# A change to a kernel

A Trainium2 kernel in Tile for eight cores. Each change is traced through the code before it is run; then its result is given, and at the end why.

## The inputs

From the reference program:

~~~python
D_MODEL = 1024
BATCH = 1
SEQ = 512
DEPTH = 2
N_EVEN = (DEPTH + 1) // 2
N_ODD = DEPTH // 2
ATTN_HEADS = 4
QK_DIM = 64
V_DIM = 2 * QK_DIM
ATTN_WIDTH = ATTN_HEADS * V_DIM
Q_BLOCK = 128
LRU_WIDTH = D_MODEL // 2
LRU_HEADS = 4
LRU_HEAD_DIM = LRU_WIDTH // LRU_HEADS
CONV_WIDTH = 4
LRU_C = 8.0
LRU_MIN_RAD = 0.9
LRU_MAX_RAD = 0.999
Q_COLS = ATTN_HEADS * 2 * QK_DIM
K_COLS = ATTN_HEADS * 2 * QK_DIM
V_COLS = ATTN_WIDTH
IN_COLS = Q_COLS + K_COLS + V_COLS + 2 * LRU_WIDTH
MIX_WIDTH = ATTN_WIDTH + LRU_WIDTH
FOURIER_GROUPS = 4
FOURIER_GROUP_DIM = D_MODEL // FOURIER_GROUPS
D_FF = -(-8 * D_MODEL // (3 * 256)) * 256
EPS = 1e-6
kernel_name = 'hybrid_diffattn_rglru_fnet_encoder'
_drawn_inputs = setup_float32
def setup_float32(seed: int = 0) -> dict:
    key = jax.random.key(0)
    ks = jax.random.split(key, 24)
    f32 = jnp.float32
    D = D_MODEL
    nrm = lambda k, shape, s: jax.random.normal(k, shape, f32) * s
    gain = lambda k, shape: 1.0 + 0.05 * jax.random.normal(k, shape, f32)
    rad2 = jax.random.uniform(ks[20], (N_EVEN, 2, LRU_WIDTH), f32,
                              LRU_MIN_RAD ** 2, LRU_MAX_RAD ** 2)
    a0 = jnp.sqrt(rad2)
    return {
        'x': jax.random.normal(ks[0], (BATCH, SEQ, D), f32),
        'ln_mix_pre': gain(ks[1], (DEPTH, D)),
        'ln_mix_post': gain(ks[2], (DEPTH, D)),
        'ln_ffn_pre': gain(ks[3], (DEPTH, D)),
        'ln_ffn_post': gain(ks[4], (DEPTH, D)),
        'w_in': nrm(ks[5], (N_EVEN, D, IN_COLS), D ** -0.5),
        'w_mix_out': nrm(ks[6], (N_EVEN, MIX_WIDTH, D), MIX_WIDTH ** -0.5),
        'lambda_q1': nrm(ks[7], (N_EVEN, QK_DIM), 0.1),
        'lambda_k1': nrm(ks[8], (N_EVEN, QK_DIM), 0.1),
        'lambda_q2': nrm(ks[9], (N_EVEN, QK_DIM), 0.1),
        'lambda_k2': nrm(ks[10], (N_EVEN, QK_DIM), 0.1),
        'attn_subln': gain(ks[11], (N_EVEN, V_DIM)),
        'conv_w': nrm(ks[12], (N_EVEN, CONV_WIDTH, LRU_WIDTH), CONV_WIDTH ** -0.5),
        'conv_b': nrm(ks[13], (N_EVEN, LRU_WIDTH), 0.01),
        'lru_w_a': nrm(ks[14], (N_EVEN, 2, LRU_HEADS, LRU_HEAD_DIM, LRU_HEAD_DIM), LRU_HEAD_DIM ** -0.5),
        'lru_b_a': nrm(ks[15], (N_EVEN, 2, LRU_WIDTH), 0.01),
        'lru_w_i': nrm(ks[16], (N_EVEN, 2, LRU_HEADS, LRU_HEAD_DIM, LRU_HEAD_DIM), LRU_HEAD_DIM ** -0.5),
        'lru_b_i': nrm(ks[17], (N_EVEN, 2, LRU_WIDTH), 0.01),
        'lru_lambda': jnp.log(a0) - jnp.log1p(-a0),
        'w_fourier_out': nrm(ks[18], (N_ODD, D, D), D ** -0.5),
        'w_ffn_gate': nrm(ks[19], (DEPTH, D, D_FF), D ** -0.5),
        'w_ffn_up': nrm(ks[21], (DEPTH, D, D_FF), D ** -0.5),
        'w_ffn_down': nrm(ks[22], (DEPTH, D_FF, D), D_FF ** -0.5),
    }
def setup_float32(seed=0):
    import zlib
    import numpy as np
    out = dict(_drawn_inputs(seed))
    spreads = {}
    factors = {'lambda_q2': 5.371,
     'lambda_k2': 26.618,
     'lru_b_a': 51.938,
     'lru_b_i': 31.575,
     'lambda_q1': 64.0,
     'lambda_k1': 64.0}
    for name, (base, spread) in spreads.items():
        noise = np.random.default_rng([zlib.crc32(name.encode()), seed]).standard_normal(out[name].shape)
        drawn = base * np.exp(spread * noise) if base else spread * noise
        out[name] = __import__('jax').numpy.asarray(drawn.astype(out[name].dtype))
    for name, factor in factors.items():
        out[name] = (out[name] * factor).astype(out[name].dtype)
    return out
def setup_inputs():
    return {k: jnp.asarray(v).astype(jnp.bfloat16) for k, v in setup_float32(0).items()}
~~~

## The kernel

This version passes the check below.

~~~python
import numpy as np
import ml_dtypes
import concourse.bass as bass
from concourse import mybir
BF = mybir.dt.bfloat16
F32 = mybir.dt.float32
I16 = mybir.dt.int16
ACT = mybir.ActivationFunctionType
OP = mybir.AluOpType
GROUPS = [list(range(8))]
ALL = ("core_a", "core_b", "hbm")
def input_shard_spec():
    return {
        "w_ffn_gate": (None, None, ALL),
        "w_ffn_up": (None, None, ALL),
    }
def _bf(a):
    return np.ascontiguousarray(a).astype(ml_dtypes.bfloat16)
def _tables():
    p = np.arange(128)
    t = {}
    t["c_id"] = _bf(np.eye(128))
    per = np.zeros((8, 128, 131))
    for c in range(8):
        for m in range(128):
            per[c, 64 * (c % 2) + m % 64, m] = 1.0
        per[c, :, 128] = 8.0 * 2.0 ** (-2.0 * (c // 2 + 1))
        per[c, :, 129 + c % 2] = 1.0
    t["c_per"] = _bf(per)
    d = np.arange(256)
    ang = 2 * np.pi * ((d[:, None] * d[None, :]) % 256) / 256.0
    fd = np.zeros((128, 2, 2, 256))
    for c in range(2):
        fd[:, c, 0, :] = np.cos(ang)[128 * c : 128 * c + 128] / 16.0
        fd[:, c, 1, :] = -np.sin(ang)[128 * c : 128 * c + 128] / 16.0
    t["c_fd"] = _bf(fd)
    fs = np.zeros((8, 128, 4, 128))
    for c in range(8):
        s = 64 * c + np.arange(64)
        q = np.arange(4)[None, :]
        tt = 64 * (p[:, None] // 16) + 32 * (q // 2) + 2 * (p[:, None] % 16) + q % 2
        a = 2 * np.pi * ((tt[:, :, None] * s[None, None, :]) % 512) / 512.0
        fs[c, :, :, :64] = np.cos(a) / np.sqrt(512.0)
        fs[c, :, :, 64:] = np.sin(a) / np.sqrt(512.0)
    t["c_fs"] = _bf(fs)
    return t
def kernel(tc, ins, outs):
    nc = tc.nc
    with (
        tc.sbuf_pool(name="const", bufs=1) as cp,
        tc.sbuf_pool(name="wts", bufs=1) as wp,
        tc.sbuf_pool(name="work", bufs=1) as sp,
        tc.psum_pool(name="ps", bufs=1) as pp,
        nc.allow_non_contiguous_dma(reason="small strided parameter loads"),
        nc.allow_low_precision(reason="bf16 activations"),
        tc.manual_schedule(
            engines={
                mybir.EngineType.PE,
                mybir.EngineType.Activation,
                mybir.EngineType.SP,
                mybir.EngineType.DVE,
            }
        ),
    ):
        _emit(tc, nc, ins, outs[0], cp, wp, sp, pp)
def _emit(tc, nc, ins, out, cp, wp, sp, pp):
    act, ve, pe, gp = nc.scalar, nc.vector, nc.tensor, nc.gpsimd
    tab = {k: nc.inline_tensor(v, name=k) for k, v in _tables().items()}
    def bank(k, dt=F32):
        return pp.tile([128, 512] if dt == F32 else [128, 1024], dt, name=f"bk{k}", tag=f"bk{k}")
    def load(o, i):
        return nc.sync.dma_start(out=o, in_=i)
    def sload(o, i):
        return nc.gpsimd.dma_start(out=o, in_=i)
    def table(name):
        act.preload_act_table_set(name)
    def after(later, earlier):
        tc.add_manual_dep(
            later.ins,
            earlier.ins.name,
            mybir.DependencyInfo(mybir.DependencyClass.Sync, mybir.DependencyReason.DATA),
        )
    NLE, EXPS, SILU = "natural_log_exp_and_others", "exp_and_others", "silu_and_others"
    x = ins["x"]
    w_in = ins["w_in"]
    xin = [sp.tile([128, 1024], BF, name=f"xin{i}", tag=f"A{i}") for i in range(4)]
    for i in range(4):
        load(xin[i][:], x[0, 128 * i : 128 * i + 128, :])
    ident = cp.tile([128, 128], BF, name="ident")
    act.dma_start(out=ident[:], in_=tab["c_id"][:, :])
    ident = ident[:]
    rows0 = cp.tile([16, 128], BF, name="rows0")
    act.dma_start(out=rows0[:], in_=ins["ln_mix_pre"][:, :].rearrange("l (c p) -> (l c) p", p=128))
    table(NLE)
    it = sp.tile([128, 896], mybir.dt.int32, name="it", tag="pT")
    gp.iota(it[:], pattern=[[-1, 896]], base=384, channel_multiplier=1)
    wz = cp.tile([128, 512], BF, name="wz")
    ve.memset(wz[:], 0.0)
    rows = cp.tile([8, 128], BF, name="rows")
    rows2 = cp.tile([32, 128], BF, name="rows2")
    ve.memset(rows2[:], 0.0)
    eps = cp.tile([128, 1], F32, name="eps")
    ve.memset(eps[:], 1e-6)
    identf = cp.tile([128, 128], F32, name="identf")
    ones = cp.tile([128, 128], BF, name="ones")
    ve.memset(ones[:], 1.0 / 128.0)
    tiny = cp.tile([128, 1], F32, name="tiny")
    ve.memset(tiny[:], 5.5e-20)
    xr = sp.tile([128, 516], BF, name="xr")
    ve.memset(xr[:], 0.0)
    def warm(n, rhs=None, k=7):
        ps = bank(k)
        for _ in range(n):
            if rhs is None:
                pe.matmul(ps[:], wz[:, 0:128], wz[:], start=True, stop=True)
            else:
                pe.matmul(ps[:, 0 : rhs.shape[-1]], wz[:, 0:128], rhs, start=True, stop=True)
    pid = nc.partition_id()
    head = pid // 2
    par = pid % 2
    def wcol(t, start, n):
        return load(t, w_in[0, :, bass.ds(start, n)].rearrange("(k p) n -> p k n", p=128))
    wxr = wp.tile([128, 8, 128], BF, name="wxr")
    wqk = wp.tile([128, 8, 128], BF, name="wqk")
    wyg = wp.tile([128, 8, 64], BF, name="wyg")
    wv = wp.tile([128, 8, 128], BF, name="wv")
    wcol(wxr[:], head * 128 + 1536, 128)
    wcol(wqk[:, :, 0:64], pid * 64, 64)
    wcol(wqk[:, :, 64:128], pid * 64 + 512, 64)
    wcol(wyg[:], pid * 64 + 2048, 64)
    last_mix = wcol(wv[:], head * 128 + 1024, 128)
    lam4 = cp.tile([128, 4, 64], BF, name="lam4")
    for k, nm in enumerate(("lambda_q1", "lambda_k1", "lambda_q2", "lambda_k2")):
        load(lam4[:, k, :], ins[nm][0:1, :].to_broadcast([128, 64]))
    per = cp.tile([128, 131], BF, name="per")
    sload(rows[0:4, :], ins["conv_w"][0, :, bass.ds(head * 128, 128)])
    for k, nm in ((7, "lru_lambda"), (5, "lru_b_a"), (6, "lru_b_i")):
        sload(
            rows[k : k + 1, :].rearrange("o (d p) -> o d p", d=2),
            ins[nm][0:1, :, bass.ds(pid * 64, 64)],
        )
    sload(rows[4:5, :], ins["conv_b"][0:1, bass.ds(head * 128, 128)])
    sload(per[:], tab["c_per"][bass.ds(pid, 1), :, :].rearrange("o p c -> (o p) c"))
    sel = per[:, 0:128]
    wa = wp.tile([128, 2, 64], BF, name="wa")
    wi = wp.tile([128, 2, 64], BF, name="wi")
    for t, nm in ((wa, "lru_w_a"), (wi, "lru_w_i")):
        src = ins[nm][0, :, :, :, :].rearrange("d h p c -> d (h p) c")
        sload(t[:], src[:, bass.ds(head * 128, 128), bass.ds(par * 64, 64)].rearrange("d p c -> p d c"))
    sload(rows2[0:16, :], ins["ln_ffn_pre"][:, :].rearrange("l (c p) -> (l c) p", p=128))
    sload(rows2[16:17, :], ins["attn_subln"][0:1, :])
    wmo, gpost = {}, {}
    xres = [sp.tile([128, 256], BF, name=f"xres{f}") for f in range(2)]
    for l in range(2):
        for nm in ("ln_mix_post", "ln_ffn_post"):
            gpost[nm, l] = cp.tile([128, 256], BF, name=f"{nm}{l}")
    def load_xres(f, k):
        load(xres[f][32 * k : 32 * k + 32, :], x[0, bass.ds(pid * 64 + 32 * f, 32), 256 * k : 256 * k + 256])
    def load_gpost(nm, l, k):
        load(
            gpost[nm, l][32 * k : 32 * k + 32, :],
            ins[nm][l : l + 1, 256 * k : 256 * k + 256].to_broadcast([32, 256]),
        )
    src = ins["w_mix_out"][0, 512:1024, :].rearrange("(p q) c -> p q c", q=4)
    for q in range(4):
        wmo[4 + q] = wp.tile([128, 1024], BF, name=f"wmo{4 + q}", tag=f"wmo{4 + q}")
        load(wmo[4 + q][:], src[:, q, :])
        load_xres(0, q)
    for h in range(4):
        wmo[h] = wp.tile([128, 1024], BF, name=f"wmo{h}", tag=f"wmo{h}")
        load(wmo[h][:], ins["w_mix_out"][0, 128 * h : 128 * h + 128, :])
        load_xres(1, h)
    wg, wu, wd = {}, {}, {0: {}, 1: {}}
    paced = []
    def pace(ld, dep=None):
        if dep is not None:
            after(ld, dep)
        elif len(paced) >= 4:
            after(ld, paced[-4])
        paced.append(ld)
    def load_gu(l):
        for nm, dct in (("w_ffn_gate", wg), ("w_ffn_up", wu)):
            t = wp.tile([128, 8, 352], BF, name=f"{nm}{l}")
            src = ins[nm][l, :, :].rearrange("(k p) n -> p k n", p=128)
            dct[l] = t
            n = 2 if l == 0 else 4
            for c in range(n):
                cs = slice(8 // n * c, 8 // n * (c + 1))
                ld = load(t[:, cs, :], src[:, cs, :])
                if l == 1:
                    pace(ld)
                elif nm == "w_ffn_gate":
                    for k in range(2):
                        load_gpost("ln_mix_post", 0, 2 * c + k)
    CH = [(t, r) for t in range(3) for r in range(8)]
    def load_down(l, chunks, tag=None, dep=None):
        gated = dep is not None
        for n, (t, r) in enumerate(chunks):
            m = 128 if t < 2 else 96
            tg = tag[n] if tag else f"wd{t}_{r}"
            pool = sp if tg[0] in "AC" else wp
            w = pool.tile([128, 1024], BF, name=f"wd{l}_{t}_{r}", tag=tg)
            ld = load(w[0:m, :], ins["w_ffn_down"][l, 352 * r + 128 * t : 352 * r + 128 * t + m, :])
            if l == 1 or gated:
                pace(ld, dep if n < 3 else None)
            wd[l][t, r] = w
    load_gu(0)
    for n, (nm, l) in enumerate((("ln_ffn_post", 0), ("ln_mix_post", 1), ("ln_ffn_post", 1))):
        for c in range(2):
            load_down(0, CH[2 * n + c : min(5, 2 * n + c + 1)])
            for k in range(2):
                load_gpost(nm, l, 2 * c + k)
    def rsqrt(o, v, scale=1.0, bias=None):
        act.activation(o, v, ACT.Ln, bias=eps[:] if bias is None else bias, scale=scale)
        return act.activation(o, o, ACT.Exp, scale=-0.5)
    hnT = [sp.tile([128, 8, 256], BF, name=f"hnT{h}", tag=f"C{h}") for h in range(2)]
    jka = sp.tile([128, 512], BF, name="jka")
    jkd = sp.tile([128, 512], BF, name="jkd")
    ssq = sp.tile([128, 2, 4], F32, name="ssq")
    r0 = sp.tile([128, 4], F32, name="r0")
    pts = [[bank(2 * h + c, BF) for c in range(2)] for h in range(2)]
    bias = cp.tile([128, 896], F32, name="bias")
    ve.scalar_tensor_tensor(bias[:], it[:], -1.0, it[:], OP.mult, OP.min)
    warm(6)
    def stats(i):
        act.activation(jka[:], xin[i][:, 0:512], ACT.Square, accum_out=ssq[:, 0, i : i + 1])
        ve.tensor_tensor_reduce(
            jkd[:], xin[i][:, 512:1024], xin[i][:, 512:1024], 1.0, 0.0, OP.mult, OP.add, ssq[:, 1, i : i + 1]
        )
    def tpose(i):
        for k in range(8):
            o = 256 * (k % 4) + 128 * (i % 2)
            pe.transpose(pts[i // 2][k // 4][:, o : o + 128], xin[i][:, 128 * k : 128 * k + 128], ident)
    cols0 = cp.tile([128, 16], F32, name="cols0")
    gmix = [cols0[:, 0:8], cols0[:, 8:16]]
    def evac(h):
        for k in range(4):
            act.activation(
                hnT[h][:, k, :], pts[h][0][:, 256 * k : 256 * k + 256], ACT.Copy, scale=gmix[0][:, k : k + 1]
            )
        ve.tensor_tensor(
            hnT[h][:, 4:8, :],
            pts[h][1][:].rearrange("p (k t) -> p k t", k=4),
            gmix[0][:, 4:8].unsqueeze(2).to_broadcast([128, 4, 256]),
            OP.mult,
        )
    stats(0)
    tpose(0)
    pc = bank(7, BF)
    pe.transpose(pc[:, 0:16], rows0[:], ident[0:16, 0:16])
    stats(1)
    ve.tensor_copy(cols0[:], pc[:, 0:16])
    ve.tensor_copy(identf[:], ident)
    tpose(1)
    stats(2)
    evac(0)
    tpose(2)
    tpose(3)
    stats(3)
    ve.tensor_tensor(ssq[:, 0, :], ssq[:, 0, :], ssq[:, 1, :], OP.add)
    rsqrt(r0[:], ssq[:, 0, :], 1.0 / 1024.0)
    evac(1)
    def proj(w, m, ps, h):
        for k in range(8):
            pe.matmul(ps[0:m, 256 * h : 256 * h + 256], w[:, k, :], hnT[h][:, k, :], start=(k == 0), stop=(k == 7))
    ps_xr, ps_qk = bank(4), bank(5)
    proj(wxr, 128, ps_xr, 0)
    ps_b = bank(7)
    for i in range(4):
        pe.matmul(
            ps_b[:, 128 * i : 128 * i + 128],
            r0[:, i : i + 1].to_broadcast([128, 128]),
            identf[:],
            start=True,
            stop=True,
        )
    pc = bank(0, BF)
    pe.transpose(pc[:, 0:8], rows[:], ident[0:8, 0:8])
    proj(wxr, 128, ps_xr, 1)
    proj(wqk, 128, ps_qk, 0)
    rB = sp.tile([128, 512], F32, name="rB", tag="xnA")
    act.activation(rB[:], ps_b[:], ACT.Copy)
    cols = cp.tile([128, 8], F32, name="cols")
    ve.tensor_copy(cols[:], pc[:, 0:8])
    cwf, cbf, lf = cols[:, 0:4], cols[:, 4:5], cols[:, 5:8]
    hb = cp.tile([128, 2], F32, name="hb")
    la = cp.tile([128, 4], F32, name="la")
    ls4 = cp.tile([128, 2], F32, name="ls4")
    ve.tensor_scalar(la[:, 0:1], lf[:, 2:3], 0.0, None, OP.min)
    ve.scalar_tensor_tensor(la[:, 1:2], la[:, 0:1], 2.0, lf[:, 2:3], OP.mult, OP.subtract)
    act.activation(la[:, 1:2], la[:, 1:2], ACT.Exp)
    act.activation(la[:, 1:2], la[:, 1:2], ACT.Ln, bias=1.0)
    table(EXPS)
    diag = cp.tile([128, 4, 128], BF, name="diag")
    ve.tensor_tensor(
        diag[:],
        ident.unsqueeze(1).to_broadcast([128, 4, 128]),
        cwf.unsqueeze(2).to_broadcast([128, 4, 128]),
        OP.mult,
    )
    ve.tensor_tensor(xr[:, 2:514], ps_xr[:], rB[:], OP.mult)
    slope = cp.tile([128, 1], F32, name="slope")
    ve.tensor_copy(slope[:], per[:, 128:129])
    ve.tensor_scalar(bias[:], bias[:], slope[:, 0:1], None, OP.mult)
    ve.tensor_scalar(hb[:], lf[:, 0:2], 0.5, None, OP.mult)
    ve.tensor_sub(ls4[:, 0:1], la[:, 0:1], la[:, 1:2])
    ve.tensor_scalar(ls4[:, 1:2], ls4[:, 0:1], -4.0, None, OP.mult)
    ve.tensor_scalar(ls4[:, 0:1], ls4[:, 0:1], 4.0, None, OP.mult)
    ps_c = bank(6)
    for jj in range(4):
        pe.matmul(ps_c[:], diag[:, jj, :], xr[:, jj : jj + 512], start=(jj == 0), stop=(jj == 3))
    xc = sp.tile([128, 512], BF, name="xc")
    act.activation(xc[:], ps_c[:], ACT.Identity, bias=cbf)
    lt = cp.tile([128, 64], F32, name="lt")
    lv = cp.tile([128, 6], F32, name="lv")
    for k in range(2):
        ve.tensor_tensor_reduce(
            lt[:], lam4[:, 2 * k, :], lam4[:, 2 * k + 1, :], 1.0, 0.0, OP.mult, OP.add, lv[:, k : k + 1]
        )
    act.activation(lv[:, 0:2], lv[:, 0:2], ACT.Exp)
    gp.tensor_tensor(lv[:, 2:3], lv[:, 0:1], lv[:, 1:2], OP.subtract)
    gp.tensor_scalar(lv[:, 2:3], lv[:, 2:3], 0.2, None, OP.add)
    proj(wqk, 128, ps_qk, 1)
    kT = sp.tile([64, 512], BF, name="kT")
    qT = sp.tile([64, 512], BF, name="qT")
    ve.tensor_tensor(kT[:], ps_qk[64:128, :], rB[64:128, :], OP.mult)
    ve.tensor_tensor(qT[:], ps_qk[0:64, :], rB[0:64, :], OP.mult)
    mx = sp.tile([128, 4], F32, name="mx")
    sm = sp.tile([128, 4], F32, name="sm")
    pn, pex, s = {}, {}, {}
    def score(i):
        ps_s = bank(i)
        pe.matmul(ps_s[:], qT[:, 128 * i : 128 * i + 128], kT[:], start=True, stop=True)
        s[i] = sp.tile([128, 512], F32, name=f"s{i}", tag=f"s{i}")
        ve.tensor_tensor_reduce(
            s[i][:], ps_s[:], bias[:, 384 - 128 * i : 896 - 128 * i], 1.0, -3.0e38, OP.add, OP.max, mx[:, i : i + 1]
        )
    def gate(w0, w1, bk):
        ps = bank(bk)
        pe.matmul(ps[0:64, :], w0, xc[:], start=True, stop=True)
        pe.matmul(ps[64:128, :], w1, xc[:, ::-1], start=True, stop=True)
        return ps
    ps_r = gate(wa[:, 0, :], wa[:, 1, :], 4)
    ps_i = gate(wi[:, 0, :], wi[:, 1, :], 7)
    ps_x2 = gate(sel[:, 0:64], sel[:, 64:128], 6)
    tr = sp.tile([128, 512], F32, name="tr")
    ti = sp.tile([128, 512], F32, name="ti")
    av = sp.tile([128, 512], F32, name="av")
    th = sp.tile([128, 512], F32, name="th")
    a2 = sp.tile([128, 512], F32, name="a2")
    y = sp.tile([64, 512], F32, name="y")
    y2 = sp.tile([64, 512], F32, name="y2")
    gl = sp.tile([64, 512], F32, name="gl")
    C = [slice(0, 256), slice(256, 512)]
    act.activation(tr[:], ps_r[:], ACT.Tanh, bias=hb[:, 0:1], scale=0.5)
    act.activation(av[:], tr[:], ACT.Exp, bias=ls4[:, 0:1], scale=ls4[:, 0:1])
    act.activation(th[:], tr[:], ACT.Tanh, bias=ls4[:, 1:2], scale=ls4[:, 1:2])
    act.activation(ti[:], ps_i[:], ACT.Tanh, bias=hb[:, 1:2], scale=0.5)
    for i in range(4):
        score(i)
        if i % 2:
            ve.tensor_scalar(mx[:, i - 1 : i + 1], mx[:, i - 1 : i + 1], -0.125, None, OP.mult)
    ps_yg = bank(5)
    proj(wyg, 64, ps_yg, 0)
    proj(wyg, 64, ps_yg, 1)
    gp.tensor_tensor(a2[:], av[:], av[:], OP.mult)
    ve.tensor_tensor(y[:], ps_yg[0:64, :], rB[0:64, :], OP.mult)
    def softmax_exp(i):
        pex[i] = sp.tile([128, 512], BF, name=f"pe{i}")
        act.activation(
            pex[i][:], s[i][:], ACT.Exp, bias=mx[:, i : i + 1], scale=0.125, accum_out=sm[:, i : i + 1]
        )
    def softmax_norm(i):
        ve.reciprocal(sm[:, i : i + 1], sm[:, i : i + 1])
        pn[i] = sp.tile([128, 512], BF, name=f"pn{i}")
        ve.tensor_scalar(pn[i][:], pex[i][:], sm[:, i : i + 1], None, OP.mult)
    ve.scalar_tensor_tensor(lv[:, 3:4], lv[:, 2:3], -1.0, lv[:, 2:3], OP.mult, OP.max)
    ve.tensor_scalar(lv[:, 3:4], lv[:, 3:4], 1.0, None, OP.max)
    ve.reciprocal(lv[:, 3:4], lv[:, 3:4])
    gp.tensor_tensor(lv[:, 4:5], lv[:, 2:3], per[:, 130:131], OP.mult)
    gp.tensor_tensor(lv[:, 4:5], per[:, 129:130], lv[:, 4:5], OP.subtract)
    gp.tensor_tensor(lv[:, 4:5], lv[:, 4:5], lv[:, 3:4], OP.mult)
    gp.tensor_tensor(lv[:, 5:6], lv[:, 3:4], lv[:, 3:4], OP.mult)
    gp.tensor_scalar(lv[:, 5:6], lv[:, 5:6], 1e-6, None, OP.mult)
    softmax_exp(0)
    softmax_exp(1)
    gp.tensor_scalar(a2[:], a2[:], 1.0, None, OP.add)
    gp.tensor_tensor(th[:], a2[:], th[:], OP.mult)
    softmax_exp(2)
    act.activation(y2[:], y[:], ACT.Square, scale=0.21145920643)
    ps_v = bank(0)
    for i in range(4):
        for k in range(8):
            pe.matmul(
                ps_v[:, 128 * i : 128 * i + 128],
                hnT[i // 2][:, k, 128 * (i % 2) : 128 * (i % 2) + 128],
                wv[:, k, :],
                start=(k == 0),
                stop=(k == 7),
            )
    pc = bank(7, BF)
    pe.transpose(pc[:, 0:32], rows2[:], ident[0:32, 0:32])
    v = sp.tile([128, 4, 128], BF, name="v")
    pT = sp.tile([128, 4, 512], BF, name="pT", tag="pT")
    def p_trans(i):
        pt = bank((1, 2, 3, 4)[i], BF)
        for kc in range(4):
            pe.transpose(pt[:, 128 * kc : 128 * kc + 128], pn[i][:, 128 * kc : 128 * kc + 128], ident)
        return pt
    def p_evac(i, pt):
        ve.tensor_copy(pT[:, :, 128 * i : 128 * i + 128], pt[:, 0:512].rearrange("p (k q) -> p k q", k=4))
    softmax_norm(0)
    pt0 = p_trans(0)
    ve.scalar_tensor_tensor(y2[:], y2[:], 1.0, y[:], OP.add, OP.mult)
    ve.tensor_tensor(
        v[:], ps_v[:].rearrange("p (k q) -> p k q", k=4), r0[:].unsqueeze(2).to_broadcast([128, 4, 128]), OP.mult
    )
    softmax_exp(3)
    act.activation(y2[:], y2[:], ACT.Tanh, scale=0.7978845608028654)
    table(NLE)
    softmax_norm(1)
    pt1 = p_trans(1)
    ve.scalar_tensor_tensor(ti[:], ti[:], 1.0, ps_x2[:], OP.add, OP.mult)
    softmax_norm(2)
    pt2 = p_trans(2)
    p_evac(0, pt0)
    p_evac(1, pt1)
    softmax_norm(3)
    pt3 = p_trans(3)
    gp.tensor_scalar(gl[:], y2[:], 1.0, 0.5, OP.add, OP.mult)
    gp.tensor_tensor(gl[:], gl[:], y[:], OP.mult)
    quad = cp.tile([128, 128], F32, name="quad")
    q32 = cp.tile([128, 32], F32, name="q32")
    gp.tensor_tensor(q32[:], ident[:, 0:32], ident[:, 32:64], OP.add)
    gp.tensor_tensor(q32[:], q32[:], ident[:, 64:96], OP.add)
    gp.tensor_tensor(q32[:], q32[:], ident[:, 96:128], OP.add)
    gp.tensor_scalar(
        quad[:].rearrange("p (k m) -> p k m", k=4),
        q32[:].unsqueeze(1).to_broadcast([128, 4, 32]),
        1.0 / 1024.0,
        None,
        OP.mult,
    )
    sq = sp.tile([128, 512], F32, name="sq", tag="a2")
    hh = sp.tile([128, 512], F32, name="hh", tag="tr")
    for n, c in enumerate(C):
        act.activation(sq[:, c], th[:, c], ACT.Ln, scale=0.25, bias=tiny[:])
        act.activation(sq[:, c], sq[:, c], ACT.Exp, scale=0.5)
    ps_o = bank(5)
    def o_mm(i):
        q = slice(128 * i, 128 * i + 128)
        for kc in range(4):
            pe.matmul(ps_o[:, q], v[:, kc, :], pT[:, kc, q], start=(kc == 0), stop=(kc == 3))
    o_mm(0)
    o_mm(1)
    for i, pt in ((2, pt2), (3, pt3)):
        act.activation(
            pT[:, :, 128 * i : 128 * i + 128], pt[:, 0:512].rearrange("p (k q) -> p k q", k=4), ACT.Copy
        )
        o_mm(i)
    for n, c in enumerate(C):
        gp.tensor_tensor(sq[:, c], sq[:, c], ti[:, c], OP.mult)
        ve.tensor_tensor_scan(
            hh[:, c], av[:, c], sq[:, c], 0.0 if n == 0 else hh[:, 255:256], OP.mult, OP.add
        )
    hs_ = sp.tile([64, 512], F32, name="hs_", tag="ti")
    rsend = sp.tile([64, 8, 64], BF, name="rsend")
    rsf = rsend[:].rearrange("p s f -> p (s f)")
    back = hh[64:128, ::-1]
    for eng, c in ((gp, slice(288, 512)), (ve, slice(0, 288))):
        ve.tensor_tensor(hs_[:, c], hh[0:64, c], back[:, c], OP.add)
        sent = eng.tensor_tensor(rsf[:, c], hs_[:, c], gl[:, c], OP.mult)
    cols2 = cp.tile([128, 32], F32, name="cols2")
    ve.tensor_copy(cols2[:], pc[:, 0:32])
    gffn = [cols2[:, 0:8], cols2[:, 8:16]]
    sg = cp.tile([128, 1], F32, name="sg")
    ve.tensor_scalar(sg[:], cols2[:, 16:17], 0.8, None, OP.mult)
    osend = sp.tile([128, 8, 64], BF, name="osend")
    act.activation(osend[:].rearrange("p s f -> p (s f)"), ps_o[:], ACT.Copy, scale=lv[:, 4:5])
    orecv = sp.tile([128, 8, 64], BF, name="orecv")
    rrecv = sp.tile([128, 4, 64], BF, name="rrecv")
    def exchange(items):
        with tc.collective(replica_groups=GROUPS, shared_outs=[o for o, _, _ in items], sems=len(items)) as cc:
            sems = list(cc.sems)
            for (o, i, kw), rs in zip(items, sems):
                inc = cc.remote_dma_broadcast_einops(o, i, remote_sem=rs, **kw)
                cc.wait_inc(rs, inc, acquire=[o])
    exchange(
        [
            (orecv[:], osend[:], dict(rearrange="R p S f -> S p R f")),
            (rrecv[:], rsend[:], dict(rearrange="R (p q) S f -> S (R p) q f", sizes={"q": 4})),
        ]
    )
    load_down(0, CH[5:14], dep=sent)
    warm(4, k=2)
    ps_0 = bank(1)
    s2 = []
    for f in range(2):
        S0 = sp.tile([128, 1], F32, name=f"S0{f}")
        act.activation(jka[:, 0:256], xres[f][:], ACT.Square, accum_out=S0[:])
        pe.matmul(ps_0[:, f : f + 1], quad[:], S0[:], start=True, stop=True)
        s2.append(sp.tile([128, 1], F32, name=f"s2_in{f}"))
    warm(2, k=2)
    def coltile(ps, lhsT, w, first, last):
        for k in range(4):
            i = pe.matmul(
                ps[32 * k : 32 * k + 32, 0:256], lhsT, w[:, 256 * k : 256 * k + 256], start=first, stop=last
            )
        return i
    ps_m = [bank(6), bank(7)]
    od = sp.tile([128, 4, 64], F32, name="od")
    ov = orecv[:].rearrange("p (h m) f -> p h m f", m=2)
    ve.tensor_tensor(od[:], ov[:, :, 0, :], ov[:, :, 1, :], OP.add)
    osq = sp.tile([128, 256], BF, name="osq")
    act.activation(osq[:], od[:].rearrange("p h f -> p (h f)"), ACT.Square)
    ps_n = bank(3)
    pe.matmul(ps_n[:, 0:256], ones[:], osq[:], start=True, stop=True)
    for k in range(4):
        coltile(ps_m[0], rrecv[:, k, 0:32], wmo[4 + k], k == 0, False)
    orr = sp.tile([128, 256], F32, name="orr")
    rsqrt(orr[:], ps_n[:, 0:256], bias=lv[:, 5:6])
    on = sp.tile([128, 256], BF, name="on")
    ve.scalar_tensor_tensor(on[:], od[:].rearrange("p h f -> p (h f)"), sg[:], orr[:], OP.mult, OP.mult)
    for f in range(2):
        ve.tensor_scalar(s2[f][:], ps_0[:, f : f + 1], 1e-6, None, OP.add)
    for k in range(4):
        i = coltile(ps_m[1], rrecv[:, k, 32:64], wmo[4 + k], k == 0, False)
    for f in range(2):
        for k in range(4):
            coltile(ps_m[f], on[:, 64 * k + 32 * f : 64 * k + 32 * f + 32], wmo[k], False, k == 3)
    class Row:
        def __init__(self, f, ps, g, xold, s2, name, last=False):
            self.f, self.ps, self.g, self.xold, self.s2, self.last = f, ps, g, xold, s2, last
            self.name = f"{name}{f}"
            self.S = sp.tile([128, 4], F32, name="S_" + self.name)
            self.sc = sp.tile([128, 8], F32, name="sc_" + self.name)
            self.r1 = self.sc[:, 0:1]
        def sums(self):
            self.scaled()
            self.products()
        def scaled(self):
            S, f = self.S, self.f
            self.w = w = sp.tile([128, 256], F32, name="w_" + self.name, tag=f"s{2 + f}")
            sq = (jka[:, 0:256], self.ps[:, 0:256], ACT.Square)
            if self.last:
                act.activation(*sq, accum_out=S[:, 0:1])
            ve.tensor_tensor(w[:], self.ps[:, 0:256], self.g[:], OP.mult)
            if not self.last:
                act.activation(*sq, accum_out=S[:, 0:1])
        def products(self):
            S, w = self.S, self.w
            if not self.last:
                for k, (o, m) in enumerate(((self.xold, 2.0), (w, 1.0))):
                    ve.tensor_tensor_reduce(
                        jkd[:, 0:256], w[:], o[:], m, 0.0, OP.mult, OP.add, S[:, 2 + k : 3 + k]
                    )
        def means(self):
            psr, self.psq = bank(2 + 2 * self.f), bank(3 + 2 * self.f)
            pe.matmul(psr[:, 0:1], quad[:], self.S[:, 0:1], start=True, stop=True)
            if not self.last:
                pe.matmul(self.psq[:, 0:2], quad[:], self.S[:, 2:4], start=True, stop=True)
            rsqrt(self.r1, psr[:, 0:1])
        def update(self):
            sc, r1, s2 = self.sc, self.r1, self.s2
            ve.tensor_copy(sc[:, 4:5], self.psq[:, 0:1])
            ve.scalar_tensor_tensor(sc[:, 1:2], self.psq[:, 1:2], r1, sc[:, 4:5], OP.mult, OP.add)
            rsqrt(sc[:, 3:4], sc[:, 1:2], scale=r1, bias=s2)
            self.x = sp.tile([128, 256], F32, name="xn_" + self.name, tag=f"xn{self.name[0:2]}{self.f}")
            ve.scalar_tensor_tensor(self.x[:], self.w[:], r1, self.xold[:], OP.mult, OP.add)
            ve.scalar_tensor_tensor(sc[:, 2:3], sc[:, 1:2], r1, s2, OP.mult, OP.add)
            self.hn = sp.tile([128, 256], BF, name="hn_" + self.name, tag=f"hn{self.f}")
            self.hn_op = ve.tensor_scalar(self.hn[:], self.x[:], sc[:, 3:4], None, OP.mult)
            self.s2new = sc[:, 2:3]
    def gather_T(row, g, l):
        f = row.f
        items, rcv = [], []
        pt = bank(1 if f == 0 else 5, BF)
        for j in range(2):
            pe.transpose(pt[:, 128 * j : 128 * j + 128], row.hn[:, 128 * j : 128 * j + 128], ident)
        for j in range(2):
            snd = sp.tile([128, 4, 32], BF, name=f"snd{l}{f}{j}", tag=f"snd{f}{j}")
            row.sent = ve.tensor_tensor(
                snd[:],
                pt[:, 128 * j : 128 * j + 128].rearrange("p (k f) -> p k f", k=4),
                g.rearrange("p (k j) -> p j k", j=2)[:, j, :].unsqueeze(2).to_broadcast([128, 4, 32]),
                OP.mult,
            )
            rcv.append(sp.tile([128, 8, 4, 32], BF, name=f"rcv{l}{f}{j}", tag=f"rcv{f}{j}"))
            items.append((rcv[j][:], snd[:], dict(repeat="R p k f -> S p R k f")))
        exchange(items)
        return rcv
    M = (128, 128, 96)
    def gate_up(l, f, rcv, hook):
        W = (wg[l], wu[l])
        P = [(j, k) for j in range(2) for k in range(4)]
        h01 = sp.tile([128, 8, 2, 32], BF, name=f"h01_{l}{f}", tag=f"h01_{f}")
        h2 = sp.tile([128, 8, 32], BF, name=f"h2_{l}{f}", tag=f"h2_{f}")
        g01 = sp.tile([128, 8, 2, 32], BF, name=f"g01_{l}{f}", tag=f"g01_{f}")
        g2 = sp.tile([128, 8, 32], BF, name=f"g2_{l}{f}", tag=f"g2_{f}")
        for t in range(3):
            m = M[t]
            ps = [bank(2 * t), bank(2 * t + 1)]
            def mm(kd, n):
                j, k = P[n]
                return pe.matmul(
                    ps[kd][0:m, 0:256],
                    W[kd][:, 2 * k + j, 128 * t : 128 * t + m],
                    rcv[j][:, :, k, :],
                    start=(n == 0),
                    stop=(n == 7),
                )
            for n in range(4):
                for kd in range(2):
                    i = mm(kd, n)
                hook(t, n, i)
            for kd in range(2):
                for n in range(4, 8):
                    i = mm(kd, n)
            hook(t, 7, i)
            sg_ = sp.tile([128, 256], F32, name=f"sg{l}{t}{f}", tag=("s0", "s1", "th")[t])
            act.activation(sg_[0:m, :], ps[0][0:m, 0:256], ACT.Silu)
            ve.tensor_tensor(
                (h01[:, :, t, :] if t < 2 else h2[0:m, :, :]),
                sg_[0:m, :].rearrange("p (s f) -> p s f", s=8),
                ps[1][0:m, 0:256].rearrange("p (s f) -> p s f", s=8),
                OP.mult,
            )
        a2a = dict(rearrange="R p S f -> S p R f")
        exchange(
            [
                (g01[:].rearrange("p s t f -> p s (t f)"), h01[:].rearrange("p s t f -> p s (t f)"), a2a),
                (g2[0:96, :, :], h2[0:96, :, :], a2a),
            ]
        )
        return [g01[:, :, 0, :], g01[:, :, 1, :], g2[0:96, :, :]]
    def down(l, f, hr, hook=None):
        pd = bank(6 + f)
        for n, (t, r) in enumerate(CH):
            i = coltile(pd, hr[t][:, r, :], wd[l][t, r][0 : M[t], :], n == 0, n == 23)
            if hook:
                hook(n, i)
        return pd
    wf = []
    fs = wp.tile([128, 4, 128], BF, name="fs")
    fd = wp.tile([128, 2, 2, 256], BF, name="fd")
    def loads0(i):
        load_down(0, CH[14:], dep=i)
        pace(load(fs[:], tab["c_fs"][bass.ds(pid, 1), :, :, :].rearrange("o p q c -> (o p) q c")))
        pace(load(fd[:], tab["c_fd"][:, :, :, :]))
        for k in range(8):
            t = wp.tile([128, 1024], BF, name=f"wf{k}", tag=f"wmo{k}")
            pace(load(t[:], ins["w_fourier_out"][0, 128 * k : 128 * k + 128, :]))
            wf.append(t)
        load_gu(1)
    def loads1(i):
        load_down(1, CH[8:], dep=i)
    def block(l, ps, g, xold, s2, name, loads):
        A = Row(0, ps[0], g, xold[0], s2[0], name)
        B = Row(1, ps[1], g, xold[1], s2[1], name)
        A.sums()
        A.means()
        B.scaled()
        warm((6, 7)[l], k=0)
        A.update()
        rA = gather_T(A, gffn[l], l)
        loads(A.sent)
        B.products()
        warm(5, k=0)
        B.means()
        B.update()
        table(SILU)
        rB = []
        def hook(t, n, i):
            if (t, n) == (0, 7):
                rB.extend(gather_T(B, gffn[l], l))
        hA = gate_up(l, 0, rA, hook)
        hB = gate_up(l, 1, rB, lambda t, n, i: None)
        table(NLE)
        pA = down(l, 0, hA)
        return A, B, pA, hB
    def after_ffn(l, A, B, pA, hB, last):
        g = gpost["ln_ffn_post", l]
        C = Row(0, pA, g, A.x, A.s2new, f"f{l}", last)
        C.sums()
        pB = down(l, 1, hB, lambda n, i: C.means() if n == (5 if last else 12) else None)
        return C, Row(1, pB, g, B.x, B.s2new, f"f{l}", last)
    A, B, pA, hB = block(0, ps_m, gpost["ln_mix_post", 0], xres, [s2[0][:], s2[1][:]], "m0", loads0)
    fdg = [sp.tile([128, 4, 2, 256], BF, name=f"fdg{h}", tag=f"C{h}") for h in range(2)]
    for k in range(8):
        ve.tensor_scalar(fdg[k // 4][:, k % 4, :, :], fd[:, k % 2, :, :], gmix[1][:, k : k + 1], None, OP.mult)
    A, B = after_ffn(0, A, B, pA, hB, False)
    def gather_F(row):
        f = row.f
        xg = [sp.tile([128, 2, 2, 256], BF, name=f"xg{f}{j}", tag=f"rcv{f}{j}") for j in range(2)]
        exchange(
            [
                (
                    xg[k // 2][:, k % 2, :, :],
                    row.hn[32 * k : 32 * k + 32, :],
                    dict(repeat="R (p q) c -> S (R p) q c", sizes={"q": 2}),
                )
                for k in range(4)
            ]
        )
        return xg
    ps_p = [bank(k) for k in range(4)]
    pqT = sp.tile([128, 8, 128], BF, name="pqT")
    def seq_mix(f, xg):
        for k in range(4):
            for e in range(2):
                for q in range(2):
                    i = pe.matmul(
                        ps_p[k][:, 128 * e : 128 * e + 128],
                        xg[k // 2][:, k % 2, q, 128 * e : 128 * e + 128],
                        fs[:, 2 * f + q, :],
                        start=(f == e == q == 0),
                        stop=(f == e == q == 1),
                    )
            if f == 1:
                dst = pqT[:, 2 * k : 2 * k + 2, :].rearrange("p k c -> p (k c)")
                if k % 2 == 0:
                    ve.tensor_copy(dst, ps_p[k][:, 0:256])
                else:
                    act.activation(dst, ps_p[k][:, 0:256], ACT.Copy)
        return i
    A.update()
    xgA = gather_F(A)
    B.sums()
    warm(3, k=4)
    B.means()
    warm(3, k=4)
    B.update()
    xgB = gather_F(B)
    i = seq_mix(0, xgA)
    load_down(1, CH[:4], tag=["A0", "A1", "A2", "A3"], dep=i)
    load_down(1, CH[4:8])
    warm(3, k=4)
    seq_mix(1, xgB)
    fT = sp.tile([128, 8, 64], BF, name="fT")
    for hf in range(2):
        psf = bank(4 + hf)
        for kk in range(4):
            k = 4 * hf + kk
            gq, e = k // 2, k % 2
            for n in range(4):
                c, cs = n // 2, n % 2
                pe.matmul(
                    psf[:, 64 * kk : 64 * kk + 64],
                    fdg[gq // 2][:, 2 * (gq % 2) + c, cs, 128 * e : 128 * e + 128],
                    pqT[:, 2 * gq + c, 64 * cs : 64 * cs + 64],
                    start=(n == 0),
                    stop=(n == 3),
                )
        dst = fT[:, 4 * hf : 4 * hf + 4, :].rearrange("p k c -> p (k c)")
        if hf == 0:
            ve.tensor_copy(dst, psf[:, 0:256])
        else:
            act.activation(dst, psf[:, 0:256], ACT.Copy)
    ps_f = [bank(6), bank(7)]
    for f in range(2):
        for k in range(8):
            coltile(ps_f[f], fT[:, k, 32 * f : 32 * f + 32], wf[k], k == 0, k == 7)
    A, B, pA, hB = block(
        1, ps_f, gpost["ln_mix_post", 1], [A.x, B.x], [A.s2new, B.s2new], "m1", loads1
    )
    A, B = after_ffn(1, A, B, pA, hB, True)
    for row in (A, B):
        f = row.f
        if row is B:
            B.sums()
            B.means()
        x4 = sp.tile([128, 256], BF, name=f"x4{f}")
        ve.scalar_tensor_tensor(x4[:], row.w[:], row.r1, row.xold[:], OP.mult, OP.add)
        og = sp.tile([128, 8, 256], BF, name=f"og{f}", tag=f"C{f}")
        K = [slice(32 * k, 32 * k + 32) for k in range(4)]
        exchange([(og[K[k], :, :], x4[K[k], :], dict(repeat="R p c -> S p R c")) for k in range(4)])
        for k in range(4):
            (nc.scalar if row is B and k % 2 == 0 else nc.sync).dma_start(
                out=out[0, :, 256 * k : 256 * k + 256].rearrange("(r h p) c -> p r h c", h=2, p=32)[:, :, f, :],
                in_=og[K[k], :, :],
            )
~~~

## The check

Each version is built for the chip and then run in the instruction-level simulator with its race detector on. The run must end, and the outputs must be finite and agree with the reference within bounds. A version can fail by a data race, a semaphore race, a deadlock, NaN or inf, wrong values, a read of memory that it has not written, or a refusal by the build. The simulator fills memory that was never written with NaN and refuses most reads of bytes that still belong to an earlier tile. Tile gives a tile its slot at its first write; tiles of one tag take their slots in the order in which the code first writes them, while other ready work may be reordered; a deadlock over slots is found when the kernel is built.

## Change 1, to the kernel above

~~~diff
--- before.py
+++ after.py
@@ -170,7 +170,7 @@
         wmo[h] = wp.tile([128, 1024], BF, name=f"wmo{h}", tag=f"wmo{h}")
         load(wmo[h][:], ins["w_mix_out"][0, 128 * h : 128 * h + 128, :])
         load_xres(1, h)
-    wg, wu, wd = {}, {}, {0: {}, 1: {}}
+    wgu, wd = {}, {0: {}, 1: {}}
     paced = []
     def pace(ld, dep=None):
         if dep is not None:
@@ -179,19 +179,20 @@
             after(ld, paced[-4])
         paced.append(ld)
     def load_gu(l):
-        for nm, dct in (("w_ffn_gate", wg), ("w_ffn_up", wu)):
-            t = wp.tile([128, 8, 352], BF, name=f"{nm}{l}")
+        t = wgu[l] = wp.tile([128, 8, 736], BF, name=f"wgu{l}")
+        n = 2 if l == 0 else 4
+        for nm, o in (("w_ffn_gate", 0), ("w_ffn_up", 384)):
             src = ins[nm][l, :, :].rearrange("(k p) n -> p k n", p=128)
-            dct[l] = t
-            n = 2 if l == 0 else 4
             for c in range(n):
                 cs = slice(8 // n * c, 8 // n * (c + 1))
-                ld = load(t[:, cs, :], src[:, cs, :])
+                ld = load(t[:, cs, o : o + 352], src[:, cs, :])
                 if l == 1:
                     pace(ld)
-                elif nm == "w_ffn_gate":
+                elif o == 0:
                     for k in range(2):
                         load_gpost("ln_mix_post", 0, 2 * c + k)
+    def copy_gu(l):
+        gp.tensor_copy(wgu[l][:, :, 352:384], wgu[l][:, :, 704:736])
     CH = [(t, r) for t in range(3) for r in range(8)]
     def load_down(l, chunks, tag=None, dep=None):
         gated = dep is not None
@@ -233,8 +234,12 @@
             pe.transpose(pts[i // 2][k // 4][:, o : o + 128], xin[i][:, 128 * k : 128 * k + 128], ident)
     cols0 = cp.tile([128, 16], F32, name="cols0")
     gmix = [cols0[:, 0:8], cols0[:, 8:16]]
-    def evac(h):
-        for k in range(4):
+    def evac(h, na):
+        if na < 4:
+            ve.tensor_scalar(
+                hnT[h][:, 3, :], pts[h][0][:, 768:1024], gmix[0][:, 3:4], None, OP.mult
+            )
+        for k in range(na):
             act.activation(
                 hnT[h][:, k, :], pts[h][0][:, 256 * k : 256 * k + 256], ACT.Copy, scale=gmix[0][:, k : k + 1]
             )
@@ -253,13 +258,13 @@
     ve.tensor_copy(identf[:], ident)
     tpose(1)
     stats(2)
-    evac(0)
+    evac(0, 4)
     tpose(2)
     tpose(3)
     stats(3)
     ve.tensor_tensor(ssq[:, 0, :], ssq[:, 0, :], ssq[:, 1, :], OP.add)
     rsqrt(r0[:], ssq[:, 0, :], 1.0 / 1024.0)
-    evac(1)
+    evac(1, 3)
     def proj(w, m, ps, h):
         for k in range(8):
             pe.matmul(ps[0:m, 256 * h : 256 * h + 256], w[:, k, :], hnT[h][:, k, :], start=(k == 0), stop=(k == 7))
@@ -492,15 +497,14 @@
         ]
     )
     load_down(0, CH[5:14], dep=sent)
-    warm(4, k=2)
+    copy_gu(0)
+    warm(7, k=2)
     ps_0 = bank(1)
-    s2 = []
+    s2, S0 = [], []
     for f in range(2):
-        S0 = sp.tile([128, 1], F32, name=f"S0{f}")
-        act.activation(jka[:, 0:256], xres[f][:], ACT.Square, accum_out=S0[:])
-        pe.matmul(ps_0[:, f : f + 1], quad[:], S0[:], start=True, stop=True)
+        S0.append(sp.tile([128, 1], F32, name=f"S0{f}"))
+        act.activation(jka[:, 0:256], xres[f][:], ACT.Square, accum_out=S0[f][:])
         s2.append(sp.tile([128, 1], F32, name=f"s2_in{f}"))
-    warm(2, k=2)
     def coltile(ps, lhsT, w, first, last):
         for k in range(4):
             i = pe.matmul(
@@ -517,14 +521,15 @@
     pe.matmul(ps_n[:, 0:256], ones[:], osq[:], start=True, stop=True)
     for k in range(4):
         coltile(ps_m[0], rrecv[:, k, 0:32], wmo[4 + k], k == 0, False)
+    for k in range(4):
+        i = coltile(ps_m[1], rrecv[:, k, 32:64], wmo[4 + k], k == 0, False)
     orr = sp.tile([128, 256], F32, name="orr")
     rsqrt(orr[:], ps_n[:, 0:256], bias=lv[:, 5:6])
     on = sp.tile([128, 256], BF, name="on")
     ve.scalar_tensor_tensor(on[:], od[:].rearrange("p h f -> p (h f)"), sg[:], orr[:], OP.mult, OP.mult)
     for f in range(2):
+        pe.matmul(ps_0[:, f : f + 1], quad[:], S0[f][:], start=True, stop=True)
         ve.tensor_scalar(s2[f][:], ps_0[:, f : f + 1], 1e-6, None, OP.add)
-    for k in range(4):
-        i = coltile(ps_m[1], rrecv[:, k, 32:64], wmo[4 + k], k == 0, False)
     for f in range(2):
         for k in range(4):
             coltile(ps_m[f], on[:, 64 * k + 32 * f : 64 * k + 32 * f + 32], wmo[k], False, k == 3)
@@ -591,40 +596,44 @@
         return rcv
     M = (128, 128, 96)
     def gate_up(l, f, rcv, hook):
-        W = (wg[l], wu[l])
+        W = wgu[l]
         P = [(j, k) for j in range(2) for k in range(4)]
         h01 = sp.tile([128, 8, 2, 32], BF, name=f"h01_{l}{f}", tag=f"h01_{f}")
         h2 = sp.tile([128, 8, 32], BF, name=f"h2_{l}{f}", tag=f"h2_{f}")
         g01 = sp.tile([128, 8, 2, 32], BF, name=f"g01_{l}{f}", tag=f"g01_{f}")
         g2 = sp.tile([128, 8, 32], BF, name=f"g2_{l}{f}", tag=f"g2_{f}")
-        for t in range(3):
-            m = M[t]
+        def mm(ps, n, o, m, first, last):
+            j, k = P[n]
+            return pe.matmul(ps, W[:, 2 * k + j, o : o + m], rcv[j][:, :, k, :], start=first, stop=last)
+        def rows(ap):
+            return ap.rearrange("p (s f) -> p s f", s=8)
+        for t in range(2):
             ps = [bank(2 * t), bank(2 * t + 1)]
-            def mm(kd, n):
-                j, k = P[n]
-                return pe.matmul(
-                    ps[kd][0:m, 0:256],
-                    W[kd][:, 2 * k + j, 128 * t : 128 * t + m],
-                    rcv[j][:, :, k, :],
-                    start=(n == 0),
-                    stop=(n == 7),
-                )
+            O = (128 * t, 384 + 128 * t)
             for n in range(4):
                 for kd in range(2):
-                    i = mm(kd, n)
+                    i = mm(ps[kd][:, 0:256], n, O[kd], 128, n == 0, False)
                 hook(t, n, i)
             for kd in range(2):
                 for n in range(4, 8):
-                    i = mm(kd, n)
+                    i = mm(ps[kd][:, 0:256], n, O[kd], 128, False, n == 7)
             hook(t, 7, i)
-            sg_ = sp.tile([128, 256], F32, name=f"sg{l}{t}{f}", tag=("s0", "s1", "th")[t])
-            act.activation(sg_[0:m, :], ps[0][0:m, 0:256], ACT.Silu)
-            ve.tensor_tensor(
-                (h01[:, :, t, :] if t < 2 else h2[0:m, :, :]),
-                sg_[0:m, :].rearrange("p (s f) -> p s f", s=8),
-                ps[1][0:m, 0:256].rearrange("p (s f) -> p s f", s=8),
-                OP.mult,
-            )
+            sg_ = sp.tile([128, 256], F32, name=f"sg{l}{t}{f}", tag=f"s{t}")
+            act.activation(sg_[:], ps[0][:, 0:256], ACT.Silu)
+            ve.tensor_tensor(h01[:, :, t, :], rows(sg_[:]), rows(ps[1][:, 0:256]), OP.mult)
+        px, py = bank(4), bank(5)
+        for n in range(4):
+            for h in range(2):
+                mm(py[64 * h : 64 * h + 64, 0:256], n + 4 * h, 640, 64, n == 0, n == 3)
+        for n in range(8):
+            mm(px[:, 0:256], n, 256, 128, n == 0, n == 7)
+        up = sp.tile([64, 2, 256], F32, name=f"up{l}{f}", tag="y")
+        act.activation(up[:, 0, :], py[64:128, 0:256], ACT.Copy)
+        ve.tensor_tensor(up[:, 1, :], py[0:64, 0:256], up[:, 0, :], OP.add)
+        sg_ = sp.tile([128, 256], F32, name=f"sg{l}2{f}", tag="th")
+        act.activation(sg_[0:96, :], px[0:96, 0:256], ACT.Silu)
+        ve.tensor_tensor(h2[64:96, :, :], rows(sg_[64:96, :]), rows(px[96:128, 0:256]), OP.mult)
+        ve.tensor_tensor(h2[0:64, :, :], rows(sg_[0:64, :]), rows(up[:, 1, :]), OP.mult)
         a2a = dict(rearrange="R p S f -> S p R f")
         exchange(
             [
@@ -653,6 +662,7 @@
             wf.append(t)
         load_gu(1)
     def loads1(i):
+        copy_gu(1)
         load_down(1, CH[8:], dep=i)
     def block(l, ps, g, xold, s2, name, loads):
         A = Row(0, ps[0], g, xold[0], s2[0], name)
@@ -705,43 +715,28 @@
         return xg
     ps_p = [bank(k) for k in range(4)]
     pqT = sp.tile([128, 8, 128], BF, name="pqT")
-    def seq_mix(f, xg):
-        for k in range(4):
-            for e in range(2):
-                for q in range(2):
-                    i = pe.matmul(
-                        ps_p[k][:, 128 * e : 128 * e + 128],
-                        xg[k // 2][:, k % 2, q, 128 * e : 128 * e + 128],
-                        fs[:, 2 * f + q, :],
-                        start=(f == e == q == 0),
-                        stop=(f == e == q == 1),
-                    )
-            if f == 1:
-                dst = pqT[:, 2 * k : 2 * k + 2, :].rearrange("p k c -> p (k c)")
-                if k % 2 == 0:
-                    ve.tensor_copy(dst, ps_p[k][:, 0:256])
-                else:
-                    act.activation(dst, ps_p[k][:, 0:256], ACT.Copy)
+    fT = sp.tile([128, 8, 64], BF, name="fT")
+    def seq_mix(f, xg, k):
+        for e in range(2):
+            for q in range(2):
+                i = pe.matmul(
+                    ps_p[k][:, 128 * e : 128 * e + 128],
+                    xg[k // 2][:, k % 2, q, 128 * e : 128 * e + 128],
+                    fs[:, 2 * f + q, :],
+                    start=(f == e == q == 0),
+                    stop=(f == e == q == 1),
+                )
         return i
-    A.update()
-    xgA = gather_F(A)
-    B.sums()
-    warm(3, k=4)
-    B.means()
-    warm(3, k=4)
-    B.update()
-    xgB = gather_F(B)
-    i = seq_mix(0, xgA)
-    load_down(1, CH[:4], tag=["A0", "A1", "A2", "A3"], dep=i)
-    load_down(1, CH[4:8])
-    warm(3, k=4)
-    seq_mix(1, xgB)
-    fT = sp.tile([128, 8, 64], BF, name="fT")
-    for hf in range(2):
-        psf = bank(4 + hf)
-        for kk in range(4):
-            k = 4 * hf + kk
-            gq, e = k // 2, k % 2
+    def evacuate(k, dst, ps):
+        dst = dst.rearrange("p k c -> p (k c)")
+        if k % 2 == 0:
+            ve.tensor_copy(dst, ps)
+        else:
+            act.activation(dst, ps, ACT.Copy)
+    def chan_mix(gq):
+        psf = bank(4 + gq // 2)
+        for e in range(2):
+            kk = 2 * (gq % 2) + e
             for n in range(4):
                 c, cs = n // 2, n % 2
                 pe.matmul(
@@ -751,11 +746,28 @@
                     start=(n == 0),
                     stop=(n == 3),
                 )
-        dst = fT[:, 4 * hf : 4 * hf + 4, :].rearrange("p k c -> p (k c)")
-        if hf == 0:
-            ve.tensor_copy(dst, psf[:, 0:256])
-        else:
-            act.activation(dst, psf[:, 0:256], ACT.Copy)
+        if gq % 2:
+            evacuate(gq // 2, fT[:, 2 * gq - 2 : 2 * gq + 2, :], psf[:, 0:256])
+    A.update()
+    xgA = gather_F(A)
+    B.sums()
+    warm(3, k=4)
+    B.means()
+    warm(3, k=4)
+    B.update()
+    xgB = gather_F(B)
+    for k in range(4):
+        i = seq_mix(0, xgA, k)
+    load_down(1, CH[:4], tag=["A0", "A1", "A2", "A3"], dep=i)
+    load_down(1, CH[4:8])
+    warm(3, k=4)
+    for k in range(4):
+        seq_mix(1, xgB, k)
+        evacuate(k, pqT[:, 2 * k : 2 * k + 2, :], ps_p[k][:, 0:256])
+        if k >= 2:
+            chan_mix(k - 2)
+    chan_mix(2)
+    chan_mix(3)
     ps_f = [bank(6), bank(7)]
     for f in range(2):
         for k in range(8):
~~~

### Trace

1. Hunks in order.
 - `load_gu`: one tile `wgu{l}` [128, 8, 736] replaces the gate and up tiles. Gate goes to columns 0–351 and up to 384–735.
 - New `copy_gu`: a GpSimd copy of columns 704:736 into 352:384.
 - `evac(h, na)`: for h=1 the k=3 slice moves to VectorE, reading bank 2.
 - After the first exchange: `copy_gu(0)`, `warm(7, k=2)`, and `S0` becomes a list.
 - The `ps_m[1]` coltiles move earlier; the `ps_0` matmuls (bank 1) move later.
 - `gate_up`: t=2 becomes `px` (bank 4) and `py` (bank 5), plus a tile `up` with tag `y`.
 - `loads1`: gains `copy_gu(1)`.
 - Fourier part: `seq_mix` takes one k; new `evacuate` and `chan_mix` use banks 4 and 5, `pqT` and `fT`.

2. Space. The old pair takes 2·8·352·2 = 11264 bytes per layer, the new tile 8·736·2 = 11776, so two layers grow by 1024 bytes.
 - const: about 11648.
 - wts: 7680 for the projection and LRU weights, 16384 for wmo, 23552 for wgu, 49152 for the 24 wd tags, 3072 for fs and fd; 99840 together.
 - work: about 97570, with A 8192, C 8192, s0–s3 8192, the five scan tiles 10240, y/y2/gl 6144, rcv 8192, xn* 8192 and the rest.
 - The sum is about 209060, against about 208 KiB. It fits with some 3.7 KB left. `up` is 2·256·4 = 2048 bytes, the same as `y`.

3. Does `copy_gu` fill what `px` reads? `px` uses `W[:, 2k+j, 256:384]`: gate columns 256–351, then tile columns 352–383. The copy fills those from 704:736, which is up 320–351. `load` writes `t[:, cs, o : o + 352]`, so 384+352 = 736 is covered. `copy_gu(0)` follows `load_gu(0)` in code, and `copy_gu(1)` runs in `loads1` after `load_gu(1)` from `loads0` and before `gate_up`. Tile tracks the RAW dependencies. The operands are SBUF only, so GpSimd is legal. Those loads were queued on SP earlier and wait on nothing the copy produces.

4. `evac(1, 3)`: VectorE reads `pts[1][0][:, 768:1024]` while ScalarE reads k=0..2 of that bank. Can they collide? They touch one tile, and Tile serializes two engines on the same bank. The VectorE op comes first in code and needs only `tpose(2)`, `tpose(3)` and `cols0`, so ScalarE waits briefly and no cycle forms. All four k of hnT are written. A bf16 read of PSUM is legal; the Trainium skill's PSUM page allows reads of any dtype.

5. `ps_0`: tag `bk1` is first written by `pt1`'s sibling `pt0`, then by `ps_0`, later by `gather_T` with f=0. The order holds. Matmul f=0 writes column 0, VectorE reads it, and matmul f=1 writes column 1. Start clears bits, not data. `S0[f]` is written by the Square accumulators before either matmul. VectorE reaches these adds after `on`, which needs `orr` from `ps_n`, already issued on PE. `ps_m[1]` starts at k=0 per quadrant, and its later `on` coltiles accumulate with start False, all in one tile. This closes.

6. `gate_up`, t=2. For `py`, h=0 takes n 0..3 into partitions 0–63 and h=1 takes n 4..7 into 64–127. Each starts at n==0 in its own quadrants, so neither start clears the other's bits. `up[:, 0, :]` copies 64–127, `up[:, 1, :]` adds 0–63; that is one PSUM input. The sum covers up 256–319.
 - `h2[64:96]` multiplies gate rows 64–95 by `px[96:128]`, which holds up 320–351: the matching rows.
 - `h2[0:64]` takes two SBUF inputs, both starting at partition 0.
 - All 96 rows that `g2` sends are written.
 - Bank 5 is used by `B.means` and then by `gather_T(B)` inside the hook at (0, 7), both before `py`. Tag `y` had its last reader in `gl`. Nothing is wrong here.

7. `seq_mix(f, xg, k)`: for each k, f=0 opens bank k with start at e=q=0 and f=1 closes it at e=q=1. `ps_p` is made once, outside. The `evacuate(k, pqT...)` call reads `ps_p[k][:, 0:256]`, whose two e halves are written. Fine.

8. `chan_mix` order: the loop at k=2 calls `chan_mix(0)`, at k=3 `chan_mix(1)`, then 2 and 3. For gq it needs `pqT[:, 2 * gq + c]`, evacuated at k=gq, which is earlier. The inputs are ready.

9. The output of `chan_mix`: which tile does it fill? `psf = bank(4 + gq // 2)` sits inside the function, and `bank` does `return pp.tile(..., tag=f"bk{k}")`, a new tile on every call. The removed code called `bank(4 + hf)` once for four kk.
 - gq=0: tile P0 of bk4; kk = 0, 1; columns 0–127 written. `if gq % 2` is false, so P0 is never read.
 - gq=1: `bank(4)` again gives P1; kk = 2, 3; columns 128–255 written. Then `evacuate(0, fT[:, 0:4, :], psf[:, 0:256])` reads P1 columns 0–255.
 - Columns 0–127 of P1 were never written through P1.

10. Could the bytes pass as P0's leftover? The pool has `bufs=1`, so P1 takes the same bank at its first write, once P0 is released after its matmuls. The right numbers would physically lie there, but they belong to the earlier tile, and the simulator refuses such a read. No line hands P0 to the second call. gq=2 and gq=3 repeat this on bank 5 with `fT[:, 4:8, :]`.

11. Can P1 deadlock on P0? P0's only accessors are its eight matmuls on PE, issued before P1's. Its release therefore comes, and the build can finish.

12. Forecast. The GpSimd weight copy, the split t=2 product, the moved `ps_0` and the shared bank-2 evacuation all close. One fault remains and holds on every schedule: the VectorE copy after `chan_mix(1)` reads 128 columns of a bk4 tile that were written only under the previous bk4 tile. Layer 0 should run to that point, and the simulator should then refuse the read.

Verdict before the run: it reads memory that it has not written, or goes out of bounds (chance of passing: 4 in 100).

### Result

The version read memory that it had not written, or went out of bounds.

~~~text
concourse.bass_interp.WorkerFailure: Worker process crashed during simulation: 1 (exit code 1), 2 (exit code 1), 3 (exit code 1), 4 (exit code 1), 5 (exit code 1), 6 (exit code 1), 7 (exit code 1), 8 (exit code 1)
Worker 1 raised RuntimeError: Attempt to read data for psum tensor bk4_1361 (id: 66) accessed memory that's potentially conflicting with
- bk4_1347 (line 70, id: 65)
(The other workers' errors are in this exception's `raised`, and on stderr.)
~~~

## Trying a fix

Step 9 found it. The reader is `bk4_1361`, the tile of `chan_mix(1)`; `bk4_1347` is, by the code's order, the tile of `chan_mix(0)`, whose columns 0–127 `evacuate` needs. Both calls must share one tile; bank 5 has the same slip in `chan_mix(2)` and `chan_mix(3)`.

~~~diff
--- before.py
+++ after.py
@@ -734,6 +734,9 @@
         else:
             act.activation(dst, ps, ACT.Copy)
+    ps_h = {}
     def chan_mix(gq):
-        psf = bank(4 + gq // 2)
+        if gq % 2 == 0:
+            ps_h[gq // 2] = bank(4 + gq // 2)
+        psf = ps_h[gq // 2]
         for e in range(2):
             kk = 2 * (gq % 2) + e
~~~

Each evacuation now reads 256 columns that eight plus eight matmuls wrote through one tile: the even call makes it, the odd call finishes it. The four column groups close one after another, so a later start clears no open sum. No space is added, and the bank is free again before `block(1, ...)`. The remaining risk is a fault past this point, such as `copy_gu(1)` or the values of the split t=2 product; both recount cleanly. Chance of passing: 90 in 100.

The patched version passed the check.

The run confirms that one tile for each pair of `chan_mix` calls closes the refused read and that nothing later in the check fails, bank 5 included; the patched version was not run on a chip. The patch cures the fault: all sixteen matmuls behind each evacuation now write through the one tile that it reads. It gives up nothing, as `chan_mix(0)` still comes before the last `seq_mix` call. No other place needs mending.

## Why change 1 failed

The rule comes from the check: most reads of bytes that still belong to an earlier tile are refused, whatever they hold, and this one was. Before the change one `bank(4 + hf)` call served all four `kk`, so the evacuation read a tile that its own matmuls had filled.

On a chip the values would likely be right (not run): both tiles use the single bk4 slot, the Trainium skill's PSUM page says a `first_mm` matmul clears bits and keeps bytes it does not write, and matmuls complete in program order. The patched code issues the same matmuls and evacuations on the same banks in the same order, so the patch mends which tile owns the bytes, not the values that a chip would likely give.

The trace in hindsight. The forecast was right, by the real cause: steps 9 and 10 decided it, and the message bears them out.

Step 5 is false in "first written by `pt1`'s sibling `pt0`": bk1 is first written through `pts[0][1]`, then by `score(1)`, and `pt0` is third, before `ps_0`. Its conclusion stands. Step 6 is loose in "All 96 rows that `g2` sends": the pair `(g2[0:96, :, :], h2[0:96, :, :], a2a)` sends `h2`, and `g2` receives; all 96 rows of `h2` are written, so that conclusion stands too.

The counts recompute: 11264 against 11776 bytes, 99840 for the weights pool, eight matmuls per `gq`. The space doubt of step 2 and the deadlock doubt of step 11 are settled, as the build finished and the simulator ran to the second bk4 tile of `chan_mix`. The patched version keeps the other changed places and passes, so the doubts of steps 3 to 8 close for the check.

To carry over. When a loop body becomes a function called per part, check whether a tile allocated once for several parts is now allocated on every call, and whether a later read spans columns written under an earlier call's tile.
